# A change to a kernel

A Trainium2 kernel in raw Bass. Each change is traced through the code before it is run; then its result is given, and at the end why.

## The inputs

From the reference program:

~~~python
D_MODEL = 1024
BATCH = 1
SEQ = 1024
DEPTH = 1
CHUNK = 64
EPS = 1e-6
D_MIX = D_MODEL
SB_HEADS = 8
SB_HEAD_DIM = 64
SB_WIDTH = SB_HEADS * SB_HEAD_DIM
SB_QBLOCK = 128
GDN_HEADS = 4
GDN_HEAD_DIM = 128
GDN_WIDTH = GDN_HEADS * GDN_HEAD_DIM
CONV_WIDTH = 4
SB_QKV_COLS = 3 * SB_WIDTH
GDN_QKV_COLS = 3 * GDN_WIDTH
GDN_GATE_COLS = GDN_WIDTH
IN_COLS = SB_QKV_COLS + GDN_QKV_COLS + GDN_GATE_COLS + 2 * GDN_HEADS
PEER_HEADS = 8
N_KEYS = 128
N_EXPERTS = N_KEYS * N_KEYS
PEER_TOPK = 16
PEER_QDIM = 256
PEER_HALF = PEER_QDIM // 2
PEER_TOKEN_BLOCK = 128
kernel_name = "hybrid_sbattn_gdn_peer_layer"
_drawn_inputs = setup_inputs
def setup_inputs(seed: int = 0) -> dict:
    key = jax.random.key(seed)
    ks = jax.random.split(key, 18)
    f32 = jnp.float32
    nrm = lambda k, shape, sc: jax.random.normal(k, shape, f32) * sc
    dt = jnp.exp(jax.random.uniform(ks[8], (DEPTH, GDN_HEADS), f32, np.log(1e-3), np.log(1e-1)))
    return {
        "x": jax.random.normal(ks[0], (BATCH, SEQ, D_MODEL), f32),
        "norm1_w": 1.0 + nrm(ks[1], (DEPTH, D_MODEL), 0.02),
        "w_in": nrm(ks[2], (DEPTH, D_MODEL, IN_COLS), D_MODEL ** -0.5),
        "sb_q_norm_w": 1.0 + nrm(ks[3], (DEPTH, SB_HEAD_DIM), 0.02),
        "sb_k_norm_w": 1.0 + nrm(ks[4], (DEPTH, SB_HEAD_DIM), 0.02),
        "sb_out_norm_w": 1.0 + nrm(ks[5], (DEPTH, SB_WIDTH), 0.02),
        "gdn_conv_w": nrm(ks[6], (DEPTH, CONV_WIDTH, GDN_QKV_COLS), CONV_WIDTH ** -0.5),
        "gdn_a_log": jnp.log(jax.random.uniform(ks[7], (DEPTH, GDN_HEADS), f32, 1.0, 16.0)),
        "gdn_dt_bias": dt + jnp.log(-jnp.expm1(-dt)),
        "gdn_out_norm_w": 1.0 + nrm(ks[9], (DEPTH, GDN_HEAD_DIM), 0.02),
        "w_out": nrm(ks[10], (DEPTH, D_MIX, D_MODEL), D_MIX ** -0.5),
        "norm2_w": 1.0 + nrm(ks[11], (DEPTH, D_MODEL), 0.02),
        "peer_w_q": nrm(ks[12], (DEPTH, D_MODEL, PEER_HEADS * PEER_QDIM), D_MODEL ** -0.5),
        "peer_sub_keys_1": nrm(ks[13], (DEPTH, PEER_HEADS, N_KEYS, PEER_HALF), PEER_HALF ** -0.5),
        "peer_sub_keys_2": nrm(ks[14], (DEPTH, PEER_HEADS, N_KEYS, PEER_HALF), PEER_HALF ** -0.5),
        "peer_u": nrm(ks[15], (DEPTH, N_EXPERTS, D_MODEL), D_MODEL ** -0.5),
        "peer_v": nrm(ks[16], (DEPTH, N_EXPERTS, D_MODEL), PEER_TOPK ** -0.5),
    }
def setup_inputs(seed=0):
    import zlib
    import numpy as np
    out = dict(_drawn_inputs(seed))
    spreads = {}
    factors = {'sb_q_norm_w': 5.4,
     'sb_k_norm_w': 6.286,
     'sb_out_norm_w': 10.346,
     'gdn_out_norm_w': 15.937,
     'norm2_w': 13.164}
    for name, (base, spread) in spreads.items():
        noise = np.random.default_rng([zlib.crc32(name.encode()), seed]).standard_normal(out[name].shape)
        drawn = base * np.exp(spread * noise) if base else spread * noise
        out[name] = __import__('jax').numpy.asarray(drawn.astype(out[name].dtype))
    for name, factor in factors.items():
        out[name] = (out[name] * factor).astype(out[name].dtype)
    return out
~~~

## The kernel

This version passes the check below. Parts that the changes do not touch are left out, as marked.

~~~python
import math
from contextlib import ExitStack
import concourse.bass as bass
from concourse import mybir
F32 = mybir.dt.float32
BF16 = mybir.dt.bfloat16
U32 = mybir.dt.uint32
ALU = mybir.AluOpType
ACT = mybir.ActivationFunctionType
AX = mybir.AxisListType
P = 128
S, D = 1024, 1024
NB = S // P
KC = D // P
SBH, SBD = 8, 64
GH, GD = 4, 128
CHUNK = 64
TAPS = 4
SBW, GW = SBH * SBD, GH * GD
COL_SV = 2 * SBW
COL_G = 3 * SBW
COL_GATE = COL_G + 3 * GW
COL_AB = COL_GATE + GW
INC = COL_AB + 2 * GH
PH, NK, TOPK = 8, 128, 16
SLOTS = PH * TOPK
GS = 4
NG = SLOTS // GS
EPS = 1e-6
HALF = 512
NEG = -1e30
BIG = 3e38
GELU_C = 0.044715
GELU_S = math.sqrt(2.0 / math.pi)
CH = []
for _c in range(8):
    CH.append(("g", _c, COL_G + _c * P))
    CH.append(("s", _c, _c * P))
for _c in range(4):
    CH.append(("v", _c, COL_G + (8 + _c) * P))
NCH = len(CH)
def conv_count(n):
    return sum(k in "gv" for k, _, _ in CH[:n + 1])
def norm_count(n):
    return sum(k in "gs" for k, _, _ in CH[:n + 1])
def needs_tokens(n):
    return CH[n][0] == "v" or (CH[n][0] == "g" and CH[n][1] >= GH)
def token_count(n):
    return sum(needs_tokens(m) for m in range(n + 1))
def hybrid_layer_kernel(nc, x, norm1_w, w_in, sb_q_norm_w, sb_k_norm_w, sb_out_norm_w, gdn_conv_w,
                        gdn_a_log, gdn_dt_bias, gdn_out_norm_w, w_out, norm2_w, peer_w_q,
                        peer_sub_keys_1, peer_sub_keys_2, peer_u, peer_v, out):
    x_blk = x[0].rearrange("(n p) d -> n p d", p=P)
    out_blk = out[0].rearrange("(n p) d -> n p d", p=P)
    u_rows, v_rows = peer_u[0], peer_v[0]
    def scratch(name, shape):
        return nc.dram_tensor(name, shape, F32, kind="Internal").ap()
# ... lines 58 to 66 left out
    d_subT = scratch("d_subT", (P, 2 * PH, NK))
    d_h = scratch("d_h", (NB, P, D))
    ctx = ExitStack()
    with ctx:
        def sb(name, shape, dt=F32):
            return ctx.enter_context(nc.sbuf_tensor(name, shape, dt))
        def sem(name):
            return ctx.enter_context(nc.semaphore(name))
# ... lines 75 to 89 left out
        work = sb("work", [P, 20160])
# ... lines 91 to 103 left out
        zz = ctx.enter_context(nc.psum_tensor("zz", [P, 2 * HALF], F32))
        rr = ctx.enter_context(nc.psum_tensor("rr", [P, 2 * HALF], F32))
        ox = ctx.enter_context(nc.psum_tensor("ox", [P, 2 * HALF], F32))
        va = ctx.enter_context(nc.psum_tensor("va", [P, 2 * HALF], F32))
        def bank(t, n):
            return t[:, n * HALF:(n + 1) * HALF]
        w_in_sb = weights[:, :].rearrange("p (k n) -> p k n", k=KC)
        xT = work[:, 0:KC * S].rearrange("p (k t) -> p k t", k=KC)
        x_all = work[:, 8192:8192 + NB * D].rearrange("p (n d) -> p n d", n=NB)
        sub_in = work[:, 16384:16384 + PH * NK].rearrange("p (h k) -> p h k", h=PH)
        sub_out = work[:, 17408:17408 + PH * NK].rearrange("p (h k) -> p h k", h=PH)
        vec_rows = work[:, 18432:18560]
        A0 = 8192
        def tile_a(n):
            return work[:, A0 + n * 512:A0 + (n + 1) * 512]
        s_ring = [tile_a(n) for n in range(6)]
        e_ring = [tile_a(6 + n) for n in range(2)]
# ... lines 121 to 126 left out
        hist = work[:, A0 + 11280:A0 + 11280 + 36].rearrange("p (c k) -> p c k", c=12)
# ... lines 128 to 130 left out
        stage_x = [work[:, A0 + n * 1024:A0 + (n + 1) * 1024].rearrange("p (k t) -> p k t", k=KC) for n in range(2)]
# ... lines 132 to 145 left out
        y_buf = work[:, 18944:18944 + D]
        def T(n, m=1):
            return work[:, n * 512:(n + m) * 512]
        def heads(ap, h):
            return ap.rearrange("p (h c) -> p h c", h=h)
# ... lines 151 to 154 left out
        W = 8
# ... lines 156 to 187 left out
        ss8, ms8, y8, a8, r8 = (sm[:, 120 + 8 * n:128 + 8 * n] for n in range(5))
# ... lines 189 to 194 left out
        w_in_landed = [sem(f"w_in_landed{k}") for k in range(KC)]
        w_in_scaled = sem("w_in_scaled")
        w_in_scaled_act = sem("w_in_scaled_act")
        x_landed = [sem(f"x_landed{n}") for n in range(2)]
        x_squared, x_meaned, x_seeded, x_scaled = sem("x_squared"), sem("x_meaned"), sem("x_seeded"), sem("x_scaled")
        x_turned, xT_act, xT_dve = sem("x_turned"), sem("xT_act"), sem("xT_dve")
        sub_landed, sub_turned, sub_copied, sub_stored = (sem("sub_landed"), sem("sub_turned"),
                                                          sem("sub_copied"), sem("sub_stored"))
        projected, evacuated, convolved, exp_done = sem("projected"), sem("evacuated"), sem("convolved"), sem("exp_done")
        silu_done, squared, summed, seeded, normed = (sem("silu_done"), sem("squared"), sem("summed"),
                                                      sem("seeded"), sem("normed"))
        turned, turned_copied = sem("turned"), sem("turned_copied")
        o_stored = [sem(f"o_stored{n}") for n in range(4)]
        tok_stored = [sem(f"tok_stored{n}") for n in range(2)]
        x_staged, tok_projected = sem("x_staged"), sem("tok_projected")
        v_copied, gate_exp, gate_done, ab_sum, ab_exp, ab_done = (sem("v_copied"), sem("gate_exp"), sem("gate_done"),
                                                                   sem("ab_sum"), sem("ab_exp"), sem("ab_done"))
# ... lines 212 to 247 left out
        dotted = sem("dotted")
# ... lines 249 to 253 left out
        R_OUT, R_CONV, R_GOUT, R_Q, R_K = 8, 12, 60, 61, 62
# ... lines 255 to 263 left out
        block = ctx.enter_context(nc.Block())
        def known(e):
            e.wait_ge(consts, 1)
        def settled(e, value):
            if not isinstance(value, int):
                value = e.snap(value)
                e.compute_val(value)
            return value
        def steps_before(b):
            return b * (b + 1) // 2
        def py_loop(e, b, body):
            for t in range(1, b + 1):
                body(t)
        def fori_loop(e, b, body):
            with e.Fori(1, b + 1) as t:
                body(t)
        @block.sync
        def _(sp):
            for n in range(2):
                sp.dma_start(x_all[:, 4 * n:4 * n + 4, :],
                             x_blk[4 * n:4 * n + 4].rearrange("n p d -> p n d")).then_inc(x_landed[n], 16)
            sp.wait_ge(vec_clear, 1)
            for dst, src in vec_loads:
                sp.dma_start(dst, src).then_inc(consts_loaded, 16)
            for n, keys in enumerate((peer_sub_keys_1, peer_sub_keys_2)):
                if n:
                    sp.wait_ge(sub_turned, 1)
                sp.dma_start(sub_in, keys[0].rearrange("h k d -> k h d")).then_inc(sub_landed, 16)
                sp.wait_ge(sub_copied, n + 1)
                sp.dma_start(d_subT.rearrange("p (h c) k -> p h c k", c=2)[:, :, n, :], sub_out).then_inc(sub_stored, 16)
                sp.wait_ge(sub_stored, 16 * (n + 1))
            with sp.Fori(0, 2) as half:
                for n in range(NCH + 2):
                    m = n - 2
                    if m >= 0 and needs_tokens(m):
                        t = token_count(m) - 1
                        dst = d_gv if CH[m][0] == "v" else d_gk
# ... lines 301 to 303 left out
                    if n < NCH and CH[n][0] != "v":
                        kind, c, _ = CH[n]
                        dst = {("g", 0): d_gqT, ("g", 1): d_gkT, ("s", 0): d_qT, ("s", 1): d_kT}[kind, c // 4]
                        sp.wait_ge(normed, NCH * half + n + 1)
                        sp.dma_start(dst[bass.ds(half * 4, 4), :, c % 4, :].rearrange("b p t -> p b t"),
                                     o_ring[n % 4].rearrange("p (b t) -> p b t", b=4)).then_inc(o_stored[n % 4], 16)
            with sp.Fori(0, NB // 2) as pr:
                a0 = pr * 2
                for p in range(2):
                    sp.wait_ge(v_copied, a0 + p + 1)
                    sp.dma_start(d_v[a0 + p], v_out[p]).then_inc(a2_stored[p], 16)
                    sp.wait_ge(gate_done, a0 + p + 1)
                    sp.dma_start(d_gate[a0 + p], g_out[p]).then_inc(a2_stored[p], 16)
                    sp.wait_ge(ab_done, a0 + p + 1)
                    sp.dma_start(d_ab[a0 + p], ab_out[p]).then_inc(a2_stored[p], 16)
            for n in range(4):
                sp.wait_ge(o_stored[n], 16 * 8)
            for n in range(2):
                sp.wait_ge(tok_stored[n], 16 * 8)
                sp.wait_ge(a2_stored[n], 16 * 12)
            def key_block(t, j):
                sp.wait_ge(z_done[0], t)
                sp.wait_ge(z_done[1], t)
                sp.dma_start(kTj, d_kT[j].rearrange("p h c -> p (h c)")).then_inc(k_landed, 16)
                sp.wait_ge(pv_done[0], t)
                sp.wait_ge(pv_done[1], t)
                sp.dma_start(vj, d_v[j]).then_inc(vj_landed, 16)
            def mix_loads(b):
                t0 = steps_before(b)
                count = settled(sp, b)
                known(sp)
                sp.wait_ge(mix_done, count)
                sp.wait_ge(sc_done, 4 * b)
                for dst, src in ((ab_in[:, :], d_ab), (gkT, d_gkT), (gqT, d_gqT), (gk, d_gk), (gv, d_gv)):
# ... lines 338 to 343 left out
            def mix_tail(b):
                t1 = steps_before(b + 1)
                sp.wait_ge(z_done[0], t1)
                sp.wait_ge(z_done[1], t1)
                sp.dma_start(x_in, x_blk[b]).then_inc(xb_landed, 16)
                sp.wait_ge(mix_done, b + 1)
                sp.dma_start(T(0, 4), d_subT.rearrange("p h k -> p (h k)")).then_inc(sub_in_b, 16)
                sp.wait_ge(h_done, b + 1)
                sp.dma_start(d_h[b], h_sb).then_inc(h_stored, 16)
            def h_reload(n):
                sp.dma_start(y_buf, d_h[n]).then_inc(h_back, 16)
            def y_store(n):
                sp.wait_ge(y_done, n + 1)
                sp.dma_start(out_blk[n], y_buf).then_inc(y_stored, 16)
            def key_blocks(b, t0, loop):
                loop(sp, b, lambda t: key_block(t0 + t, b - t if isinstance(b, int) else nc.s_assert_within(
                    b - t, 0, NB - 1, skip_runtime_bounds_check_because="t runs from 1 to b")))
            def iteration(i, loop):
                key_blocks(i, steps_before(i), loop)
                mix_tail(i)
                if not isinstance(i, int) or i < NB - 1:
                    mix_loads(i + 1)
            mix_loads(0)
            sp.wait_ge(tok_projected, NB)
            sp.dma_start(w_out_sb, w_out[0].rearrange("(k p) n -> p k n", p=P)).then_inc(wout_landed, 16)
            sp.dma_start(w_q_sb, peer_w_q[0].rearrange("(k p) n -> p k n", p=P)).then_inc(wq_landed, 16)
# ... lines 370 to 391 left out
        def _(pool):
# ... lines 393 to 409 left out
            def select(m, op, base, pattern, cm, fill=0.0):
                return g.affine_select(out=m, in_=m, compare_op=op, fill=fill, base=base, pattern=pattern,
                                       channel_multiplier=cm)
# ... lines 413 to 432 left out
            def gathers(i, do_u, do_v):
# ... lines 434 to 440 left out
                if do_u:
                    if do_v:
                        mv.then_inc(idx_step, 1)
                        count = settled(pool, i - 1)
                        known(pool)
                        pool.wait_ge(idx_step, count)
                    else:
                        known(pool)
# ... lines 449 to 452 left out
                with pool.Fori(0, NG // 2) as pr:
                    g0 = pr * 2
                    for p in range(2):
# ... lines 456 to 462 left out
                        for k in range(GS):
                            if do_u:
                                count = settled(pool, GS * (NG * (i - 1) + gg) + k + 1)
                                known(pool)
                                pool.wait_ge(dotted, count)
                                nc.gpsimd.indirect_dma_start(
                                    u_ring[:, k, :], None, u_rows,
                                    bass.IndirectOffsetOnAxis(stage_u[p][:, k:k + 1], 0)).then_inc(u_landed[k], 16)
                            if do_v:
                                count = settled(pool, GS * (NG * (i - 2) + gg) + k + 1)
                                known(pool)
                                pool.wait_ge(v_used, count)
                                nc.gpsimd.indirect_dma_start(
                                    v_ring[:, k, :], None, v_rows,
                                    bass.IndirectOffsetOnAxis(stage_v[p][:, k:k + 1], 0)).then_inc(v_landed[k], 16)
            gathers(1, True, False)
            with pool.Fori(2, NB) as i:
                gathers(i, True, True)
            gathers(NB, True, True)
            gathers(NB + 1, False, True)
        @block.scalar
        def _(act):
            a = nc.scalar
            for k in range(KC):
                act.dma_start(w_in_sb[:, k, :], w_in[0, k * P:(k + 1) * P, :]).then_inc(w_in_landed[k], 16)
            act.preload_act_table_set("natural_log_exp_and_others")
            for n in range(NB):
                if n % 4 == 0:
                    act.wait_ge(x_landed[n // 4], 16)
                if n:
                    act.drain()
                a.activation(y_buf, x_all[:, n, :], ACT.Square, accum_out=ss8[:, n:n + 1])
            act.drain()
            a.activation(y8[:, 0:1], ss8[:, 0:1], ACT.Copy).then_inc(x_squared, 1)
            act.wait_ge(x_meaned, 1)
            a.activation(y8, ms8, ACT.Ln)
            act.drain()
            a.activation(y8, y8, ACT.Exp, scale=-0.5).then_inc(x_seeded, 1)
            act.wait_ge(consts_loaded, 16 * len(vec_loads))
            a.activation(a_neg[:, :], a_neg[:, :], ACT.Exp).then_inc(vec_consts, 1)
            for n in range(NB):
                act.wait_ge(x_turned, n + 1)
                a.activation(xT[:, 0:4, n * P:(n + 1) * P], heads(bank(zz if n % 2 == 0 else rr, 0), 4),
                             ACT.Copy).then_inc(xT_act, 1)
            for n in range(2):
                act.wait_ge(sub_turned, n + 1)
                if n:
                    act.wait_ge(sub_stored, 16)
                a.activation(sub_out, heads(ox[:, :], PH), ACT.Copy).then_inc(sub_copied, 1)
            act.wait_ge(vecs_ready, 1)
            for k in range(1, KC, 2):
                act.wait_ge(w_in_landed[k], 16)
                a.activation(w_in_sb[:, k, :], w_in_sb[:, k, :], ACT.Copy, scale=n1w[:, k:k + 1]).then_inc(w_in_scaled_act, 1)
            with act.Fori(0, 2) as half:
                for n in range(NCH + 8):
                    if n < NCH:
                        act.wait_ge(projected, NCH * half + n + 1)
                        if CH[n][0] == "s":
                            if n >= 6:
                                act.wait_ge(normed, NCH * half + n - 5)
                            a.activation(s_ring[n % 6], mm_bank[n % 2], ACT.Copy).then_inc(evacuated, 1)
                        else:
                            c = conv_count(n) - 1
                            if c >= 2:
                                act.wait_ge(convolved, 12 * half + c - 1)
                            a.activation(cb[c % 2][:, 3:515], mm_bank[n % 2], ACT.Copy).then_inc(evacuated, 1)
                    m = n - 1
                    if 0 <= m < NCH and CH[m][0] != "s":
# ... lines 531 to 534 left out
                    if 0 <= m < NCH and CH[m][0] != "v":
# ... lines 536 to 540 left out
                        if c >= 2:
                            act.wait_ge(summed, 16 * half + c - 1)
                        a.activation(sq_ring[c % 2], s_ring[m % 6], ACT.Square).then_inc(squared, 1)
                    m = n - 4
                    if 0 <= m < NCH and CH[m][0] != "v":
                        c = norm_count(m) - 1
                        act.wait_ge(summed, 16 * half + c + 1)
                        if c >= 2:
                            act.wait_ge(normed, NCH * half + m - 1)
                        a.activation(y_ring[c % 2], ss_bank[c % 3], ACT.Ln, bias=EPS)
                        act.drain()
                        a.activation(y_ring[c % 2], y_ring[c % 2], ACT.Exp, scale=-0.5).then_inc(seeded, 1)
                    m = n - 7
                    if 0 <= m < NCH and needs_tokens(m):
                        t = token_count(m) - 1
                        act.wait_ge(turned, 8 * half + t + 1)
                        if t >= 2:
                            act.wait_ge(tok_stored[t % 2], 16 * (4 * half + t // 2))
                        a.activation(tok_ring[t % 2], tr_bank[t % 2], ACT.Copy).then_inc(turned_copied, 1)
                all_normed, all_stored = settled(act, NCH * half + NCH), settled(act, 64 * half + 64)
                known(act)
                act.wait_ge(normed, all_normed)
                for n in range(2):
                    act.wait_ge(tok_stored[n], all_stored)
            for n in range(4):
                act.wait_ge(o_stored[n], 16 * 8)
            with act.Fori(0, NB // 2) as pr:
                a0 = pr * 2
                for p in range(2):
                    a.activation(stage_x[p], xT[:, :, bass.ds((a0 + p) * P, P)], ACT.Copy).then_inc(x_staged, 1)
                for p in range(2):
                    act.wait_ge(tok_projected, a0 + p + 1)
                    a.activation(v_out[p], av_bank[p], ACT.Copy).then_inc(v_copied, 1)
                    a.activation(g_exp[p], ag_bank[p], ACT.Exp, scale=-1.0)
                    a.activation(ab_e[p][:, 4:8], ab_bank[p][:, 4:8], ACT.Exp, scale=-1.0).then_inc(gate_exp, 1)
                    act.wait_ge(ab_sum, a0 + p + 1)
                    a.activation(ab_e[p][:, 0:4], ab_e[p][:, 0:4], ACT.Exp)
                    act.drain()
                    a.activation(ab_e[p][:, 0:4], ab_e[p][:, 0:4], ACT.Ln, bias=1.0).then_inc(ab_exp, 1)
                after = settled(act, 24 * a0 + 48)
                known(act)
                for p in range(2):
                    act.wait_ge(a2_stored[p], after)
            def fill(i, g, v):
                if not v:
                    return
                for k in range(GS):
                    n = GS * (NG * (i - 2) + g) + k + 1
                    act.wait_ge(v_used, n)
                    known(act)
                    a.activation(diag[:, k, :], ident[:, :], ACT.Copy,
                                 scale=act_w[:, bass.ds(g * GS + k, 1)]).then_inc(diag_done, 1)
            def seed(y, ms, s):
                a.activation(y, ms, ACT.Ln)
                act.drain()
                a.activation(y, y, ACT.Exp, scale=-0.5).then_inc(s, 1)
            def mixing(b, i, v, loop):
# ... lines 598 to 601 left out
                act.wait_ge(spread_done, b + 1)
                a.activation(t_qd, bank(zz, 0), ACT.Exp).then_inc(qd_exp, 1)
                act.wait_ge(decay_arg, b + 1)
                a.activation(t_dt, t_dt, ACT.Exp).then_inc(decay_exp, 1)
                act.wait_ge(tt_turned, b + 1)
                a.activation(t_T, bank(ox, 1), ACT.Copy).then_inc(tt_copied, 1)
                fill(i, 1, v)
                for lv in range(1, 6):
                    act.wait_ge(p_done, 5 * b + lv)
                    a.activation(t_p, bank(zz, 0), ACT.Copy).then_inc(p_copied, 1)
                    fill(i, 1 + lv, v)
                act.wait_ge(uw_done, b + 1)
                a.activation(t_u, bank(rr, 1), ACT.Copy)
                a.activation(t_wT, bank(ox, 1), ACT.Copy).then_inc(uw_copied, 1)
                fill(i, 7, v)
                fill(i, 8, v)
                act.wait_ge(og_done, b + 1)
                a.activation(mix[:, 512:1024], bank(ox, 0), ACT.Copy).then_inc(og_copied, 1)
                def key_step(t, g):
                    fill(i, g, v)
                    for hg in range(2):
                        act.wait_ge(z_done[hg], t + 1)
                        a.activation(att_l[hg], bank(zz, hg), ACT.Abs)
                        act.drain()
                        a.activation(att_l[hg], att_l[hg], ACT.Exp, scale=-1.0)
                        act.drain()
                        a.activation(att_l[hg], att_l[hg], ACT.Ln, bias=1.0).then_inc(l_done[hg], 1)
                    for hg in range(2):
                        act.wait_ge(arg_done[hg], t + 1)
                        a.activation(att_u[hg], att_u[hg], ACT.Exp).then_inc(w_done[hg], 1)
# ... lines 632 to 659 left out
                for q in range(4):
                    act.wait_ge(sc_done, 4 * b + q + 1)
                    a.activation(sc[:, 2 * q:2 * q + 2, :, :],
                                 bank(zz if q < 2 else rr, q % 2).rearrange("p (h c k) -> p h c k", h=2, c=2),
                                 ACT.Copy).then_inc(sc_copied, 1)
                for q in range(7):
                    fill(i, g + 7 + q, v)
# ... lines 667 to 669 left out
            def ending(i, u):
                if u:
                    act.wait_ge(gelu_arg, i)
                    a.activation(gelu_t[:, :], gelu_t[:, :], ACT.Exp, scale=-2.0 * GELU_S).then_inc(gelu_exp, 1)
            def rest_groups(i, g, v):
                with act.Fori(g, NG) as gg:
                    fill(i, gg, v)
# ... lines 677 to 690 left out
        def _(dve):
            v = nc.vector
            def spread(ap, h, n):
                return ap.unsqueeze(2).to_broadcast([P, h, n])
            def every(ap, h):
                return ap.unsqueeze(1).to_broadcast([P, h, ap.shape[1]])
            def newton(r, y, ms, a):
                v.tensor_tensor(a, y, y, ALU.mult)
                dve.drain()
                v.tensor_tensor(a, a, ms, ALU.mult)
                dve.drain()
                v.scalar_tensor_tensor(r, a, -3.0, y, ALU.add, ALU.mult)
                dve.drain()
            def one_over_one_plus(e):
                v.tensor_scalar(e, e, 1.0, BIG, ALU.add, ALU.min)
                dve.drain()
                v.reciprocal(e, e)
                dve.drain()
            v.memset(vec_rows, 0.0).then_inc(vec_clear, 1)
            dve.wait_ge(x_squared, 1)
            v.memset(hist, 0.0).then_inc(dotted, GS)
            v.tensor_scalar(ms8, ss8, 1.0 / D, EPS, ALU.mult, ALU.add).then_inc(x_meaned, 1)
            dve.wait_ge(x_seeded, 1)
            newton(r8, y8, ms8, a8)
            for n in range(NB):
                v.tensor_scalar(x_all[:, n, :], x_all[:, n, :], r8[:, n:n + 1], -0.5, ALU.mult, ALU.mult).then_inc(x_scaled, 1)
            for n in range(NB):
                dve.wait_ge(x_turned, n + 1)
                v.tensor_copy(xT[:, 4:8, n * P:(n + 1) * P], heads(bank(zz if n % 2 == 0 else rr, 1), 4)).then_inc(xT_dve, 1)
            dve.wait_ge(vec_turned, 1)
            v.tensor_copy(vecs[:, :], bank(va, 1)[:, 0:P])
            dve.drain()
            v.tensor_scalar(vecs[:, R_Q:R_Q + 1], vecs[:, R_Q:R_Q + 1], -0.5 * SBD ** -0.5, None, ALU.mult)
            v.tensor_scalar(vecs[:, R_K:R_K + 1], vecs[:, R_K:R_K + 1], -0.5, None, ALU.mult).then_inc(vecs_ready, 1)
            for k in range(0, KC, 2):
                dve.wait_ge(w_in_landed[k], 16)
                v.tensor_scalar(w_in_sb[:, k, :], w_in_sb[:, k, :], n1w[:, k:k + 1], None, ALU.mult).then_inc(w_in_scaled, 1)
            dve.wait_ge(sub_stored, 32)
            with dve.Fori(0, 2) as half:
                for n in range(NCH + 8):
                    if n < NCH and CH[n][0] != "s":
                        c = conv_count(n) - 1
                        w = [R_CONV + 12 * k + CH[n][1] + (8 if CH[n][0] == "v" else 0) for k in range(TAPS)]
                        dve.wait_ge(evacuated, NCH * half + n + 1)
                        v.tensor_copy(cb[c % 2][:, 0:3], hist[:, c, :])
                        dve.drain()
# ... lines 737 to 750 left out
                    if 0 <= m < NCH:
# ... lines 752 to 759 left out
                            v.scalar_tensor_tensor(t1, ss_bank[c % 3], EPS, t0, ALU.add, ALU.mult)
                            dve.drain()
                            v.scalar_tensor_tensor(t0, t1, -3.0, y, ALU.add, ALU.mult)
                            scale = (vecs[:, R_Q + ck // 4:R_Q + ck // 4 + 1] if kind == "s"
                                     else -0.5 * (GD ** -0.5 if ck < GH else 1.0))
                        dve.drain()
                        if m >= 4:
                            dve.wait_ge(o_stored[m % 4], 16 * (4 * half + m // 4))
                        if m >= 4 and needs_tokens(m - 4):
                            dve.wait_ge(turned, 8 * half + token_count(m - 4))
                        if kind != "v":
                            v.scalar_tensor_tensor(o_ring[m % 4], s_ring[m % 6], scale, t0, ALU.mult, ALU.mult).then_inc(normed, 1)
                        else:
                            v.tensor_copy(o_ring[m % 4], s_ring[m % 6]).then_inc(normed, 1)
                all_stored, all_turned = settled(dve, 64 * half + 64), settled(dve, 8 * half + 8)
                known(dve)
                for n in range(4):
                    dve.wait_ge(o_stored[n], all_stored)
                dve.wait_ge(turned, all_turned)
            dve.wait_ge(vec_consts, 1)
            dve.wait_ge(turned_copied, 16)
            with dve.Fori(0, NB // 2) as pr:
                a0 = pr * 2
                for p in range(2):
                    dve.wait_ge(gate_exp, a0 + p + 1)
                    v.tensor_tensor(ab_y[p], ab_bank[p][:, 0:4], dt_b[:, :], ALU.add)
                    dve.drain()
                    v.scalar_tensor_tensor(ab_e[p][:, 0:4], ab_y[p], -1.0, ab_y[p], ALU.mult, ALU.min).then_inc(ab_sum, 1)
                    one_over_one_plus(g_exp[p])
                    v.tensor_tensor(g_out[p], ag_bank[p], g_exp[p], ALU.mult).then_inc(gate_done, 1)
                    dve.wait_ge(ab_exp, a0 + p + 1)
                    v.scalar_tensor_tensor(ab_out[p][:, 0:4], ab_y[p], 0.0, ab_e[p][:, 0:4], ALU.max, ALU.add)
                    one_over_one_plus(ab_e[p][:, 4:8])
                    v.tensor_copy(ab_out[p][:, 4:8], ab_e[p][:, 4:8])
                    v.scalar_tensor_tensor(ab_out[p][:, 0:4], ab_out[p][:, 0:4], -1.0, a_neg[:, :], ALU.mult, ALU.mult).then_inc(ab_done, 1)
                after = settled(dve, 24 * a0 + 48)
                known(dve)
                for p in range(2):
                    dve.wait_ge(a2_stored[p], after)
            v.memset(g_sel, 0.0)
            dve.drain()
            def fill(i, g, u, slots=range(GS)):
                if not u:
                    return
                for k in slots:
                    dve.wait_ge(u_landed[k], 16 * (NG * (i - 1) + g + 1))
                    v.scalar_tensor_tensor(u_ring[:, k, :], u_ring[:, k, :], 1.0, hn_cur, ALU.mult, ALU.mult,
                                           accum_out=dots[:, bass.ds(g * GS + k, 1)]).then_inc(dotted, 1)
            def mixing(b, i, u, loop):
                t0 = steps_before(b)
# ... lines 810 to 1010 left out
            def ending(i, m, u, w):
# ... lines 1012 to 1032 left out
                if w:
                    dve.wait_ge(h_back, 16 * (i - 1))
                    dve.wait_ge(v_used, GS + SLOTS * (i - 1))
                    v.tensor_tensor(y_buf, va[:, :], y_buf, ALU.add).then_inc(y_done, 1)
            def rest_groups(i, g, u):
                with dve.Fori(g, NG) as gg:
                    fill(i, gg, u)
# ... lines 1040 to 1052 left out
        def _(pe):
            t_ = nc.tensor
            def mm(out_, lhsT, rhs, start=True, stop=True):
                return t_.matmul(out_, lhsT, rhs, start=start, stop=stop, skip_group_check=True)
            def turn(dst, src, n):
                for c in range(n):
                    last = t_.transpose(dst[:, c * P:(c + 1) * P], src[:, c * P:(c + 1) * P], ident[:, :])
                return last
            pe.wait_ge(consts, 1)
            t_.nop().then_inc(v_used, GS)
            for n in range(NB):
                pe.wait_ge(x_scaled, n + 1)
                if n >= 2:
                    pe.wait_ge(xT_act, n - 1)
                    pe.wait_ge(xT_dve, n - 1)
                turn((zz if n % 2 == 0 else rr)[:, :], x_all[:, n, :], KC).then_inc(x_turned, 1)
            pe.wait_ge(consts_loaded, 16 * len(vec_loads))
            turn(bank(va, 1), vec_rows, 1).then_inc(vec_turned, 1)
            for n in range(2):
                pe.wait_ge(sub_landed, 16 * (n + 1))
                if n:
                    pe.wait_ge(sub_copied, 1)
                turn(ox[:, :], work[:, 16384:17408], PH).then_inc(sub_turned, 1)
            pe.wait_ge(w_in_scaled, KC // 2)
            pe.wait_ge(w_in_scaled_act, KC // 2)
            pe.wait_ge(xT_act, NB)
            pe.wait_ge(xT_dve, NB)
            pe.wait_ge(sub_copied, 2)
            with pe.Fori(0, 2) as half:
                for n in range(NCH + 8):
                    if n < NCH:
                        col = CH[n][2]
                        if n >= 2:
                            pe.wait_ge(evacuated, NCH * half + n - 1)
                        for k in range(KC):
                            last = mm(mm_bank[n % 2], w_in_sb[:, k, col:col + P], xT[:, k, bass.ds(half * HALF, HALF)],
# ... lines 1089 to 1091 left out
                    if 0 <= m < NCH and CH[m][0] != "v":
                        c = norm_count(m) - 1
                        if c >= 3:
                            pe.wait_ge(normed, NCH * half + m - 2)
                        pe.wait_ge(squared, 16 * half + c + 1)
                        mm(ss_bank[c % 3], (ones if CH[m][0] == "g" else mean64)[:, :], sq_ring[c % 2]).then_inc(summed, 1)
                    m = n - 6
                    if 0 <= m < NCH and needs_tokens(m):
                        t = token_count(m) - 1
                        pe.wait_ge(normed, NCH * half + m + 1)
                        if t >= 2:
                            pe.wait_ge(turned_copied, 8 * half + t - 1)
                        turn(tr_bank[t % 2], o_ring[m % 4], 4).then_inc(turned, 1)
                all_normed, all_turned = settled(pe, NCH * half + NCH), settled(pe, 8 * half + 8)
                known(pe)
                pe.wait_ge(normed, all_normed)
                pe.wait_ge(turned_copied, all_turned)
            with pe.Fori(0, NB // 2) as pr:
                a0 = pr * 2
                for p in range(2):
                    pe.wait_ge(x_staged, a0 + p + 1)
                    for bk, c0, n in ((av_bank[p], COL_SV, SBW), (ag_bank[p], COL_GATE, GW), (ab_bank[p], COL_AB, 2 * GH)):
                        for k in range(KC):
                            last = mm(bk, stage_x[p][:, k, :], w_in_sb[:, k, c0:c0 + n], k == 0, k == KC - 1)
                    last.then_inc(tok_projected, 1)
                after = settled(pe, a0 + 2)
                known(pe)
                pe.wait_ge(v_copied, after)
                pe.wait_ge(gate_done, after)
                pe.wait_ge(ab_done, after)
            def fill(i, g, v, first=False, slots=range(GS)):
                if not v:
                    return
                for k in slots:
                    pe.wait_ge(v_landed[k], 16 * (NG * (i - 2) + g + 1))
                    pe.wait_ge(diag_done, GS * (NG * (i - 2) + g) + k + 1)
                    st = first and k == 0
                    mm(bank(va, 0), diag[:, k, :], v_ring[:, k, 0:512], st)
                    mm(bank(va, 1), diag[:, k, :], v_ring[:, k, 512:1024], st).then_inc(v_used, 1)
            def four(dst, lhs, rhs):
                for h in range(GH):
                    last = mm(heads(dst, 4)[:, h, :], heads(lhs, 4)[:, h, :], heads(rhs, 4)[:, h, :])
                return last
            def mixing(b, i, v, loop):
                t0 = steps_before(b)
                pe.wait_ge(g_split, b + 1)
                mm(bank(ox, 1)[:, 0:4], upto[:, :], ab_in[:, 0:4])
                mm(bank(ox, 1)[:, 4:12], ones[:, :], g_sel).then_inc(g_summed, 1)
                fill(i, 0, v, first=True)
                pe.wait_ge(diags_ready, b + 1)
                mm(bank(zz, 0), ones[:, :], t_xt)
                mm(bank(zz, 1), ones[:, :], t_p).then_inc(spread_done, 1)
                four(bank(rr, 0), gkT, gkT)
                four(bank(rr, 1), gkT, gqT).then_inc(pairs_done, 1)
                pe.wait_ge(tt_first, b + 1)
                turn(bank(ox, 1), t_TT, 4).then_inc(tt_turned, 1)
                fill(i, 1, v)
                for lv in range(1, 6):
# ... lines 1150 to 1152 left out
                    else:
                        pe.wait_ge(t_ready, 5 * b + lv - 1)
                    four(bank(zz, 0), t_xt, t_T).then_inc(p_done, 1)
                    pe.wait_ge(p_copied, 5 * b + lv)
                    if lv < 5:
# ... lines 1158 to 1161 left out
                four(bank(rr, 1), t_TT, t_vb)
                four(bank(ox, 1), t_kbg, t_TT).then_inc(uw_done, 1)
                og = bank(ox, 0)
                pe.wait_ge(uw_copied, b + 1)
# ... lines 1166 to 1252 left out
            def rest_groups(i, g):
                if isinstance(g, int) and g == 0:
                    fill(i, 0, True, first=True)
                    g = 1
                with pe.Fori(g, NG) as gg:
                    fill(i, gg, True)
                count = settled(pe, i - 1)
                known(pe)
                pe.wait_ge(y_done, count)
# ... lines 1262 to 1267 left out
_INS = ["x", "norm1_w", "w_in", "sb_q_norm_w", "sb_k_norm_w", "sb_out_norm_w", "gdn_conv_w", "gdn_a_log",
        "gdn_dt_bias", "gdn_out_norm_w", "w_out", "norm2_w", "peer_w_q", "peer_sub_keys_1", "peer_sub_keys_2",
        "peer_u", "peer_v"]
def kernel(**inputs):
# ... lines 1272 to 1276 left out
    for name in _INS:
        a = np.ascontiguousarray(inputs[name])
        arrays[f"in_{name}"] = a
        args.append(nc.dram_tensor(f"in_{name}", a.shape, mybir.dt.from_np(a.dtype), kind="ExternalInput").ap())
    out = nc.dram_tensor("out_y", (1, S, D), F32, kind="ExternalOutput").ap()
# ... lines 1282 to 1285 left out
~~~

## The check

Each version is built for the chip and then run in the instruction-level simulator with its race detector on. The run must end, and the outputs must be finite and agree with the reference within bounds. A version can fail by a data race, a semaphore race, a deadlock, NaN or inf, wrong values, a read of memory that it has not written, or a refusal by the build. The simulator fills memory that was never written with NaN and refuses most reads of bytes that still belong to an earlier tile. The race detector takes semaphore waits and drains, with what follows from them, as order. Queue order serves between TensorE's matmuls and transposes, except in the row-tile case below; on another engine it does not order a compute instruction's write after an earlier compute instruction's read, whatever the distance. It also counts as data races, when nothing orders them, two engines on one PSUM bank and 32-partition quadrant, reads included; two matmuls from different row tiles of one tiling mode into one bank and quadrant; and two Pool instructions in which different Q7 cores both read or both write the same 16 partitions, the cores being counted from each operand's start partition. A wait on an engine's compute instruction covers its earlier compute instructions. Most reads of SBUF or PSUM bytes last written under another tensor's name are refused, padding included.

## Change 1, to the kernel above

~~~diff
--- before.py
+++ after.py
@@ -32,13 +32,13 @@
 BIG = 3e38
 GELU_C = 0.044715
 GELU_S = math.sqrt(2.0 / math.pi)
+_COLS = {"g": COL_G, "v": COL_G + 8 * P, "s": 0}
 CH = []
-for _c in range(8):
-    CH.append(("g", _c, COL_G + _c * P))
-    CH.append(("s", _c, _c * P))
-for _c in range(4):
-    CH.append(("v", _c, COL_G + (8 + _c) * P))
+for _kind in "gsvgs" * 3 + "gvgss":
+    _c = sum(k == _kind for k, _, _ in CH)
+    CH.append((_kind, _c, _COLS[_kind] + _c * P))
 NCH = len(CH)
+ACT_CHUNKS = (1, 4, 7)
 def conv_count(n):
     return sum(k in "gv" for k, _, _ in CH[:n + 1])
 def norm_count(n):
@@ -110,8 +110,9 @@
         w_in_sb = weights[:, :].rearrange("p (k n) -> p k n", k=KC)
         xT = work[:, 0:KC * S].rearrange("p (k t) -> p k t", k=KC)
         x_all = work[:, 8192:8192 + NB * D].rearrange("p (n d) -> p n d", n=NB)
-        sub_in = work[:, 16384:16384 + PH * NK].rearrange("p (h k) -> p h k", h=PH)
-        sub_out = work[:, 17408:17408 + PH * NK].rearrange("p (h k) -> p h k", h=PH)
+        sub_at = [work[:, n:n + PH * NK] for n in (16384, 18560, 17408)]
+        sub_in = sub_at[0:2]
+        sub_out = [sub_at[2], sub_at[0]]
         vec_rows = work[:, 18432:18560]
         A0 = 8192
         def tile_a(n):
@@ -198,7 +199,7 @@
         x_landed = [sem(f"x_landed{n}") for n in range(2)]
         x_squared, x_meaned, x_seeded, x_scaled = sem("x_squared"), sem("x_meaned"), sem("x_seeded"), sem("x_scaled")
         x_turned, xT_act, xT_dve = sem("x_turned"), sem("xT_act"), sem("xT_dve")
-        sub_landed, sub_turned, sub_copied, sub_stored = (sem("sub_landed"), sem("sub_turned"),
+        sub_landed, sub_turned, sub_copied, sub_stored = ([sem("sub_landed0"), sem("sub_landed1")], sem("sub_turned"),
                                                           sem("sub_copied"), sem("sub_stored"))
         projected, evacuated, convolved, exp_done = sem("projected"), sem("evacuated"), sem("convolved"), sem("exp_done")
         silu_done, squared, summed, seeded, normed = (sem("silu_done"), sem("squared"), sem("summed"),
@@ -286,12 +287,11 @@
             for dst, src in vec_loads:
                 sp.dma_start(dst, src).then_inc(consts_loaded, 16)
             for n, keys in enumerate((peer_sub_keys_1, peer_sub_keys_2)):
-                if n:
-                    sp.wait_ge(sub_turned, 1)
-                sp.dma_start(sub_in, keys[0].rearrange("h k d -> k h d")).then_inc(sub_landed, 16)
+                sp.dma_start(heads(sub_in[n], PH), keys[0].rearrange("h k d -> k h d")).then_inc(sub_landed[n], 16)
+            for n in range(2):
                 sp.wait_ge(sub_copied, n + 1)
-                sp.dma_start(d_subT.rearrange("p (h c) k -> p h c k", c=2)[:, :, n, :], sub_out).then_inc(sub_stored, 16)
-                sp.wait_ge(sub_stored, 16 * (n + 1))
+                sp.dma_start(d_subT.rearrange("p (h c) k -> p h c k", c=2)[:, :, n, :],
+                             heads(sub_out[n], PH)).then_inc(sub_stored, 16)
             with sp.Fori(0, 2) as half:
                 for n in range(NCH + 2):
                     m = n - 2
@@ -310,11 +310,11 @@
             with sp.Fori(0, NB // 2) as pr:
                 a0 = pr * 2
                 for p in range(2):
-                    sp.wait_ge(v_copied, a0 + p + 1)
+                    sp.wait_ge(v_copied, a0 + p + 3)
                     sp.dma_start(d_v[a0 + p], v_out[p]).then_inc(a2_stored[p], 16)
-                    sp.wait_ge(gate_done, a0 + p + 1)
+                    sp.wait_ge(gate_done, a0 + p + 3)
                     sp.dma_start(d_gate[a0 + p], g_out[p]).then_inc(a2_stored[p], 16)
-                    sp.wait_ge(ab_done, a0 + p + 1)
+                    sp.wait_ge(ab_done, a0 + p + 3)
                     sp.dma_start(d_ab[a0 + p], ab_out[p]).then_inc(a2_stored[p], 16)
             for n in range(4):
                 sp.wait_ge(o_stored[n], 16 * 8)
@@ -485,13 +485,14 @@
             a = nc.scalar
             for k in range(KC):
                 act.dma_start(w_in_sb[:, k, :], w_in[0, k * P:(k + 1) * P, :]).then_inc(w_in_landed[k], 16)
+            a.nop().then_inc(v_copied, 2)
             act.preload_act_table_set("natural_log_exp_and_others")
             for n in range(NB):
                 if n % 4 == 0:
                     act.wait_ge(x_landed[n // 4], 16)
                 if n:
                     act.drain()
-                a.activation(y_buf, x_all[:, n, :], ACT.Square, accum_out=ss8[:, n:n + 1])
+                a.activation(work[:, 0:D], x_all[:, n, :], ACT.Square, accum_out=ss8[:, n:n + 1])
             act.drain()
             a.activation(y8[:, 0:1], ss8[:, 0:1], ACT.Copy).then_inc(x_squared, 1)
             act.wait_ge(x_meaned, 1)
@@ -506,11 +507,9 @@
                              ACT.Copy).then_inc(xT_act, 1)
             for n in range(2):
                 act.wait_ge(sub_turned, n + 1)
-                if n:
-                    act.wait_ge(sub_stored, 16)
-                a.activation(sub_out, heads(ox[:, :], PH), ACT.Copy).then_inc(sub_copied, 1)
+                a.activation(sub_out[n], (ox, zz)[n][:, :], ACT.Copy).then_inc(sub_copied, 1)
             act.wait_ge(vecs_ready, 1)
-            for k in range(1, KC, 2):
+            for k in ACT_CHUNKS:
                 act.wait_ge(w_in_landed[k], 16)
                 a.activation(w_in_sb[:, k, :], w_in_sb[:, k, :], ACT.Copy, scale=n1w[:, k:k + 1]).then_inc(w_in_scaled_act, 1)
             with act.Fori(0, 2) as half:
@@ -564,12 +563,15 @@
                     act.wait_ge(tok_stored[n], all_stored)
             for n in range(4):
                 act.wait_ge(o_stored[n], 16 * 8)
-            with act.Fori(0, NB // 2) as pr:
-                a0 = pr * 2
+            for p in range(2):
+                a.activation(stage_x[p], xT[:, :, p * P:(p + 1) * P], ACT.Copy).then_inc(x_staged, 1)
+            def pair(a0, more):
                 for p in range(2):
-                    a.activation(stage_x[p], xT[:, :, bass.ds((a0 + p) * P, P)], ACT.Copy).then_inc(x_staged, 1)
-                for p in range(2):
-                    act.wait_ge(tok_projected, a0 + p + 1)
+                    count = settled(act, a0 + p + 1)
+                    known(act)
+                    act.wait_ge(tok_projected, count)
+                    if more:
+                        a.activation(stage_x[p], xT[:, :, bass.ds((a0 + 2 + p) * P, P)], ACT.Copy).then_inc(x_staged, 1)
                     a.activation(v_out[p], av_bank[p], ACT.Copy).then_inc(v_copied, 1)
                     a.activation(g_exp[p], ag_bank[p], ACT.Exp, scale=-1.0)
                     a.activation(ab_e[p][:, 4:8], ab_bank[p][:, 4:8], ACT.Exp, scale=-1.0).then_inc(gate_exp, 1)
@@ -581,6 +583,9 @@
                 known(act)
                 for p in range(2):
                     act.wait_ge(a2_stored[p], after)
+            with act.Fori(0, NB // 2 - 1) as pr:
+                pair(pr * 2, True)
+            pair(NB - 2, False)
             def fill(i, g, v):
                 if not v:
                     return
@@ -707,8 +712,9 @@
                 v.reciprocal(e, e)
                 dve.drain()
             v.memset(vec_rows, 0.0).then_inc(vec_clear, 1)
+            v.nop().then_inc(gate_done, 2)
+            v.nop().then_inc(ab_done, 2)
             dve.wait_ge(x_squared, 1)
-            v.memset(hist, 0.0).then_inc(dotted, GS)
             v.tensor_scalar(ms8, ss8, 1.0 / D, EPS, ALU.mult, ALU.add).then_inc(x_meaned, 1)
             dve.wait_ge(x_seeded, 1)
             newton(r8, y8, ms8, a8)
@@ -722,10 +728,12 @@
             dve.drain()
             v.tensor_scalar(vecs[:, R_Q:R_Q + 1], vecs[:, R_Q:R_Q + 1], -0.5 * SBD ** -0.5, None, ALU.mult)
             v.tensor_scalar(vecs[:, R_K:R_K + 1], vecs[:, R_K:R_K + 1], -0.5, None, ALU.mult).then_inc(vecs_ready, 1)
-            for k in range(0, KC, 2):
+            for k in [k for k in range(KC) if k not in ACT_CHUNKS]:
                 dve.wait_ge(w_in_landed[k], 16)
                 v.tensor_scalar(w_in_sb[:, k, :], w_in_sb[:, k, :], n1w[:, k:k + 1], None, ALU.mult).then_inc(w_in_scaled, 1)
             dve.wait_ge(sub_stored, 32)
+            v.memset(hist, 0.0).then_inc(dotted, GS)
+            dve.drain()
             with dve.Fori(0, 2) as half:
                 for n in range(NCH + 8):
                     if n < NCH and CH[n][0] != "s":
@@ -1069,12 +1077,13 @@
             pe.wait_ge(consts_loaded, 16 * len(vec_loads))
             turn(bank(va, 1), vec_rows, 1).then_inc(vec_turned, 1)
             for n in range(2):
-                pe.wait_ge(sub_landed, 16 * (n + 1))
+                pe.wait_ge(sub_landed[n], 16)
                 if n:
-                    pe.wait_ge(sub_copied, 1)
-                turn(ox[:, :], work[:, 16384:17408], PH).then_inc(sub_turned, 1)
-            pe.wait_ge(w_in_scaled, KC // 2)
-            pe.wait_ge(w_in_scaled_act, KC // 2)
+                    pe.wait_ge(xT_act, NB)
+                    pe.wait_ge(xT_dve, NB)
+                turn((ox, zz)[n][:, :], sub_in[n], PH).then_inc(sub_turned, 1)
+            pe.wait_ge(w_in_scaled, KC - len(ACT_CHUNKS))
+            pe.wait_ge(w_in_scaled_act, len(ACT_CHUNKS))
             pe.wait_ge(xT_act, NB)
             pe.wait_ge(xT_dve, NB)
             pe.wait_ge(sub_copied, 2)
@@ -1109,16 +1118,14 @@
             with pe.Fori(0, NB // 2) as pr:
                 a0 = pr * 2
                 for p in range(2):
+                    pe.wait_ge(v_copied, a0 + p + 1)
+                    pe.wait_ge(gate_done, a0 + p + 1)
+                    pe.wait_ge(ab_done, a0 + p + 1)
                     pe.wait_ge(x_staged, a0 + p + 1)
                     for bk, c0, n in ((av_bank[p], COL_SV, SBW), (ag_bank[p], COL_GATE, GW), (ab_bank[p], COL_AB, 2 * GH)):
                         for k in range(KC):
                             last = mm(bk, stage_x[p][:, k, :], w_in_sb[:, k, c0:c0 + n], k == 0, k == KC - 1)
                     last.then_inc(tok_projected, 1)
-                after = settled(pe, a0 + 2)
-                known(pe)
-                pe.wait_ge(v_copied, after)
-                pe.wait_ge(gate_done, after)
-                pe.wait_ge(ab_done, after)
             def fill(i, g, v, first=False, slots=range(GS)):
                 if not v:
                     return
~~~

### Trace

1. The hunks, in order:
- CH is built from the string "gsvgs" * 3 + "gvgss"; ACT_CHUNKS = (1, 4, 7) is new. This touches every index n, n % 4, n % 6 and every count in the chunk loops.
- sub_in and sub_out become lists over work columns 16384, 18560 and 17408.
- sub_landed becomes two semaphores.
- SP issues both key loads at once, and the wait on sub_stored between stores goes.
- SP's waits on v_copied, gate_done and ab_done rise by 2.
- ACT gains a nop adding 2 to v_copied, and squares now go to work[:, 0:D].
- ACT copies ox, then zz, into sub_out[n], without the wait on sub_stored.
- w_in scaling is split 3 (ACT) to 5 (DVE).
- ACT's token loop becomes pair(), staging x one pair ahead.
- DVE gains two nops (gate_done, ab_done), and the hist memset moves after sub_stored 32.
- PE turns the keys into ox then zz, and its token-loop waits move to the top of each p.

2. CH by hand: 0 g0, 1 s0, 2 v0, 3 g1, 4 s1, 5 g2, 6 s2, 7 v1, 8 g3, 9 s3, 10 g4, 11 s4, 12 v2, 13 g5, 14 s5, 15 g6, 16 v3, 17 g7, 18 s6, 19 s7. That is 8 g, 8 s and 4 v, so NCH stays 20. Columns are COL_G + c*P, c*P and COL_G + (8 + c)*P, as before. Conv chunks number 12, normed g/s chunks 16, token chunks 8 (n = 2, 7, 10, 12, 13, 15, 16, 17). The constants 12 * half, 16 * half and 8 * half still hold.

3. Is s_ring reuse still right? Slot n % 6 was last used by n - 6, whose final read increments normed to NCH * half + n - 5. ACT waits for exactly `normed, NCH * half + n - 5` for an s chunk. The writes for g and v are in lines left out. hist[:, c, :] is keyed by conv order, which is the same in both halves, and the weights go by CH[n][1] plus 8 for v. Nothing breaks there.

4. Is o_ring reuse still right? SP stores a slot only under `if n < NCH and CH[n][0] != "v"`, with `.then_inc(o_stored[n % 4], 16)`. DVE, before writing o_ring[m % 4] for every kind, runs `if m >= 4: dve.wait_ge(o_stored[m % 4], 16 * (4 * half + m // 4))`. That count assumes every earlier chunk of the residue was stored. With the old order, n = 0..15 were all g or s, so each residue had 4 stores before any v.
Stores per half now, by residue: residue 0 is n = 0, 4, 8 (12 and 16 are v), 3 stores; residue 1 is 1, 5, 9, 13, 17, 5 stores; residue 2 is 6, 10, 14, 18, 4 stores; residue 3 is 3, 11, 15, 19, 4 stores.

5. First trips of half 0 on DVE. m = 0..3: no o_stored wait. m = 4: o_stored[0] >= 16, met by the store of n = 0. m = 5: o_stored[1] >= 16, met by n = 1. m = 6: o_stored[2] >= 16. The earlier chunk of residue 2 is n = 2, which is v0, and SP does not store it through o_ring. The first increment of o_stored[2] is the store of n = 6.
That store follows `sp.wait_ge(normed, NCH * half + n + 1)`, which is normed >= 7. The seventh normed increment is DVE's write for m = 6, standing behind the o_stored[2] wait. SP waits on DVE and DVE waits on SP.

6. Could anything else raise o_stored[2]? The token store path for v0 begins at `if m >= 0 and needs_tokens(m)`; its middle lines are left out. Its completion is accounted in tok_stored: ACT waits `tok_stored[t % 2], 16 * (4 * half + t // 2)`, and the end totals are 16 * 8 for each of two, matching 8 token stores per half. The o_stored end totals of 16 * 8 match the old 4 stores per residue per half, leaving no room for another incrementer before the change. No hunk adds one. The question ends in a cycle.

7. Does the stall depend on timing? Both waits are on values that only the other side's later instruction supplies, so every schedule meets it. Even past m = 6, m = 16 would want o_stored[0] >= 64 against 48, and the closing `o_stored[n], 16 * 8` would find 96 on residue 0.

8. Does anything fail earlier? Keys: sub_in[1] covers 18560..19584, beyond vec_rows (18432..18560); hist at 19472..19508 lies inside it, but its memset now follows `dve.wait_ge(sub_stored, 32)`, hence the PE read through sub_copied. sub_out[1] overwrites sub_in[0] after sub_turned 2. A wait on PE's second turn covers the first, so that read is over. The stores share sub_stored, but only the full 32 is waited for, so no partial count is mistaken.

9. PSUM: the second turn writes both zz banks after `xT_act, NB` and `xT_dve, NB`, so the evacuation reads are done. ACT reads zz after sub_turned 2, and PE goes on only after sub_copied 2. Squares into work[:, 0:1024] overlap xT chunk 0; ACT's xT copies wait x_turned, which follows x_scaled, then x_squared, issued after a drain. DVE writes xT from column 4096 only.
Whether the early ACT rings overlap 16384..17408 while store 1 reads it rests on layout lines left out, so it stays undecided.

10. Scaling: 5 DVE and 3 ACT increments match PE's waits 5 and 3, and each chunk has one owner. Token phase: seeded 2 plus a0 + p completed pairs makes PE's a0 + p + 1 mean that bank p's previous user is done, and SP's a0 + p + 3 means the present result. The first trip passes on the nops, and x_staged comes before tok_projected. It is sound, but lies beyond the stall.

11. Weighing: the o_stored[2] cycle at m = 6 in half 0 is certain on every schedule. The possible overlap in step 9 has no printed line to support it. The forecast is that the run stops with DVE waiting for o_stored[2] to reach 16 and SP waiting for normed to reach 7, with the other engines queued behind them.

Verdict before the run: it deadlocks (chance of passing: 3 in 100).

### Result

The version deadlocked.

~~~text
DeadlockException: Deadlock detected!
simulate(): machine quiescent with 7 timeline(s) still parked — deadlock:
  Core 0: DVE waits for SP, SP waits for DVE.
  The program has branches, so an instruction said to be still to come may never run.
  Core 0: DVE is stuck at I-8864 (FusedRegOps, just before kernel.py:779): o_stored2 (Sem144) is 0 and must be >= 16. SP I-122 (DMACopy, kernel.py:308) would add 16, but SP is stuck at it; 3 more instructions would add to it.
  Core 0: SP is stuck at I-122 (DMACopy, kernel.py:308): normed (Sem139) is 6 and must be >= 7. DVE I-3246 (TensorScalarPtr, kernel.py:779) adds 1 on each pass of its loop, and DVE is stuck in that loop at I-8864; 19 more instructions would add to it.
  Core 0: PE is stuck at I-6275 (RegisterAlu, just before kernel.py:1064): normed (Sem139) is 6 and must be >= 7. DVE I-3246 (TensorScalarPtr, kernel.py:779) adds 1 on each pass of its loop, and DVE is stuck in that loop at I-8864; 19 more instructions would add to it.
  Core 0: ACT is stuck at I-1322 (Activation, kernel.py:549): normed (Sem139) is 6 and must be >= 7. DVE I-3246 (TensorScalarPtr, kernel.py:779) adds 1 on each pass of its loop, and DVE is stuck in that loop at I-8864; 19 more instructions would add to it.
  Core 0: PL is stuck at I-534 (TensorCopy, kernel.py:450): topk_done (Sem234) is 0 and must be >= 1. DVE I-4054 (TensorScalarPtr, kernel.py:1016) would add 1, but comes 535 instructions after I-8864, where DVE is stuck; 2 more instructions would add to it.
~~~

## Trying a fix

Step 5 found it: o_stored2 is 0 against DVE's 16 (line 779), normed is 6 against SP's 7. Step 7's later misses share the slip. A repair must index and count o_stored by norm_count, leaving four stores per semaphore per half and every closing total right.

~~~diff
--- before.py
+++ after.py
@@ -307,5 +307,5 @@
                         sp.wait_ge(normed, NCH * half + n + 1)
                         sp.dma_start(dst[bass.ds(half * 4, 4), :, c % 4, :].rearrange("b p t -> p b t"),
-                                     o_ring[n % 4].rearrange("p (b t) -> p b t", b=4)).then_inc(o_stored[n % 4], 16)
+                                     o_ring[n % 4].rearrange("p (b t) -> p b t", b=4)).then_inc(o_stored[(norm_count(n) - 1) % 4], 16)
             with sp.Fori(0, NB // 2) as pr:
                 a0 = pr * 2
@@ -772,6 +772,7 @@
                                      else -0.5 * (GD ** -0.5 if ck < GH else 1.0))
                         dve.drain()
-                        if m >= 4:
-                            dve.wait_ge(o_stored[m % 4], 16 * (4 * half + m // 4))
+                        if m >= 4 and CH[m - 4][0] != "v":
+                            prev = norm_count(m - 4) - 1
+                            dve.wait_ge(o_stored[prev % 4], 16 * (4 * half + prev // 4 + 1))
                         if m >= 4 and needs_tokens(m - 4):
                             dve.wait_ge(turned, 8 * half + token_count(m - 4))
~~~

DVE now waits for exactly the store of chunk m - 4, when there is one. Sixteen stores per half give each semaphore four, so 64 * half + 64 and 16 * 8 hold. Store c + 4 follows DVE's wait for store c, so no two stores in flight share a semaphore. The risk is a second fault in the reordered rings or the token loop, partly in left-out lines; the printed counts there check out. Chance of passing: 87 in 100.

The patched version passed the check.

The pass confirms that matching `o_stored` increments and waits to stored chunks removes the stall; the patched version was not run on a chip. The patch cures the fault and gives up no part of the change: the semaphore index, the count and the condition of DVE's wait change, so that no store is awaited for a "v" chunk, and the ring slots stay. Indexing by `norm_count` is one repair and not the only one, as "must" in the try suggests: the index `n % 4` could stay if every wait and closing total used the real number of stores on that semaphore. The printed code shows no other place to mend. The key-buffer, scaling and token-loop hunks passed only together, so none is proven alone.

## Why change 1 failed

A count wait protects a ring slot when its threshold cannot be reached before the slot's earlier use is over, and it ends only if enough increments come from instructions that do not themselves stand behind the wait. The rule comes from the code and the message. Before the change, indices 0 to 15 were all g or s, so `m // 4` was the true store count. The cycle needs no timing, and the Trainium skill's debugging page names unsatisfiable semaphore waits as a cause of hangs, so a chip would hang too (not run).

The trace in hindsight. Step 5 decided it, on the store counts of step 4; recounted, 3, 5, 4 and 4 are right, as are 64 against 48 and the final 96 in step 7. Step 10 is false in "seeded 2 plus a0 + p completed pairs": when PE's wait for `a0 + p + 1` passes, only a0 + p - 1 blocks need be complete, which still covers the bank's previous user. Step 6 inferred around left-out lines that nothing else raises `o_stored[2]`; the message agrees, with I-122 and 3 more instructions, which fit the stores of 6, 10, 14 and 18. Step 9 left the overlap with columns 16384 to 17408 open; the patched version keeps those lines and drew no race report, which settles it for the checker only.

To carry over. When a list that drives an unrolled loop is reordered, recount for each ring slot which entries really increment its semaphore, and test every wait derived from an index such as `m // 4` against that count, up to the final totals.
